# A change to a kernel

A Trainium2 kernel in raw Bass. Each change is traced through the code before it is run; then its result is given, and at the end why.

## The inputs

From the reference program:

~~~python
D_MODEL = 1024
BATCH = 1
SEQ = 1024
DEPTH = 1
D_MIX = D_MODEL
D_A = D_MIX // 2
D_B = D_MIX - D_A
CHUNK = 128
H_A = 4
HD_A = D_A // H_A
H_B = 4
HD_B = D_B // H_B
CONV_W = 31
D_FF = 4 * D_MODEL
IN_COLS = 2 * D_A + 2 * D_B
EPS = 1e-6
DEPTH_2 = 2
N_A_LAYERS = DEPTH_2 // 2
N_B_LAYERS = DEPTH_2 - N_A_LAYERS
QB = 128
DA_HEAD_DIM = 64
DA_HEADS = D_MODEL // (2 * DA_HEAD_DIM)
DA_QK = DA_HEADS * 2 * DA_HEAD_DIM
DA_V = DA_HEADS * 2 * DA_HEAD_DIM
DA_IN = 2 * DA_QK + DA_V + DA_V
LAMBDA_INIT = tuple(0.8 - 0.6 * math.exp(-0.3 * l) for l in range(N_A_LAYERS))
SB_HEAD_DIM = 64
SB_HEADS = D_MODEL // SB_HEAD_DIM
SB_W = SB_HEADS * SB_HEAD_DIM
SB_IN = SB_W + SB_W
ROPE_THETA = 500000.0
ROT_DIM = DA_HEAD_DIM // 4
RMS_EPS = 1e-6
_drawn_inputs = setup_inputs
def setup_inputs(seed=0):
    out = dict(first_inputs(seed))
    for name, value in second_inputs(seed + 1).items():
        if name != "x":
            out[name + "_2"] = value
    return out
def setup_inputs(seed=0):
    import zlib
    import numpy as np
    out = dict(_drawn_inputs(seed))
    spreads = {}
    factors = {'sgu_ln_g': 3.856,
     'sgu_ln_b': 8.0,
     'conv_ln_b': 4.939,
     'a_norm_2': 4.021,
     'a_q_norm_2': 8.0,
     'a_k_norm_2': 8.0,
     'a_lq1_2': 7.542,
     'a_lk1_2': 5.4,
     'a_lk2_2': 4.772,
     'a_subln_2': 6.245,
     'kv_norm_2': 7.005,
     'b_norm_2': 7.102}
    for name, (base, spread) in spreads.items():
        noise = np.random.default_rng([zlib.crc32(name.encode()), seed]).standard_normal(out[name].shape)
        drawn = base * np.exp(spread * noise) if base else spread * noise
        out[name] = __import__('jax').numpy.asarray(drawn.astype(out[name].dtype))
    for name, factor in factors.items():
        out[name] = (out[name] * factor).astype(out[name].dtype)
    return out
~~~

## The kernel

This version passes the check below. Parts that the changes do not touch are left out, as marked.

~~~python
import math
from contextlib import ExitStack
import concourse.bass as bass
from concourse import mybir
F32 = mybir.dt.float32
F16 = mybir.dt.float16
BF16 = mybir.dt.bfloat16
I32 = mybir.dt.int32
ALU = mybir.AluOpType
ACT = mybir.ActivationFunctionType
AX = mybir.AxisListType
P = 128
S = 1024
D = 1024
NT = S // P
# ... lines 16 to 31 left out
    def up(self, *key, by=1):
        self.n += by
        self.value[key] = self.n
        return self.sem, by
    def at(self, *key):
        return self.sem, self.value.get(key, 1)
# ... lines 38 to 40 left out
    def then_inc(self, sem, by):
        return self
# ... lines 43 to 45 left out
    def wait_ge(self, sem, value):
        if sem and self.passed.get(sem.name, 0) < value:
            self.passed[sem.name] = value
            if self.engine:
                self.engine.wait_ge(sem, value)
    def matmul(self, *a, **k):
        return self.engine.matmul(*a, **k) if self.engine else Nothing()
    def transpose(self, *a):
        return self.engine.transpose(*a) if self.engine else Nothing()
    def dma_start(self, *a):
        return self.engine.dma_start(*a) if self.engine else Nothing()
    def activation(self, *a, **k):
        return self.engine.activation(*a, **k) if self.engine else Nothing()
# ... lines 59 to 76 left out
    def tensor_reduce(self, *a, **k):
        return self.engine.tensor_reduce(*a, **k) if self.engine else Nothing()
# ... lines 79 to 86 left out
class Banks:
    def __init__(self, ps):
        self.aps = [ps[:, 512 * i:512 * i + 512] for i in range(8)]
        self.turn, self.place, self.held, self.before, self.emptied = 0, {}, {}, {}, {}
# ... lines 91 to 93 left out
    def take(self, key):
        i = self.among[self.turn % len(self.among)]
        self.turn += 1
        return self.take_at(key, i)
    def take_at(self, key, i):
        self.place[key], self.before[key] = i, self.held.get(i)
        self.held[i] = key
        return self.aps[i]
# ... lines 102 to 104 left out
        up = signal.up(*mark)
        for key in keys:
# ... lines 107 to 138 left out
def block_kernel(nc, A):
    ctx = ExitStack()
    with ctx:
# ... lines 142 to 144 left out
        def sig(name):
            if name not in signals:
                signals[name] = Signal(ctx.enter_context(nc.semaphore("s_" + name)))
            return signals[name]
        R0 = sb("R0", [P, 8192])
# ... lines 150 to 152 left out
        RG = sb("RG", [P, 16384])
        WS = RG[:, 8192:16384]
        ident = sb("ident", [P, P])
# ... lines 156 to 172 left out
        lamt = sb("lamt", [P, 8])
        st = sb("st", [P, 64])
        rs = sb("rs", [P, 64])
        dg = sb("dg", [P, 4, P])
# ... lines 177 to 182 left out
        epst = sb("epst", [P, 1])
        PS = ctx.enter_context(nc.psum_tensor("PS", [P, 4096], F32))
        banks = Banks(PS)
# ... lines 186 to 190 left out
        def col(i, n=1):
            return scl[:, i:i + n]
# ... lines 193 to 200 left out
        def w_slot(i):
            s = tile_slot(i)
            return RG[:, 4096 * s + 4096:4096 * s + 8192].bitcast(F16)
        def w_wide(i):
            return TILES[i][1] is None
        def w_half(i, s):
            return w_slot(i)[:, 4096 * s:4096 * s + 4096].rearrange("p (k n) -> p k n", k=4 if w_wide(i) else 8)
        def w_raw(i):
            return RG[:, 12288:16384] if i == 1 else RG[:, 0:4096]
        def w_source(i):
            name, c, rows = TILES[i]
            w = A[name][0] if len(A[name].shape) == 3 else A[name]
            w = w[rows:rows + 512, :] if c is None else w[:, c:c + 512]
# ... lines 214 to 219 left out
        HT = R0[:, :].bitcast(F16).rearrange("p (t s k q) -> p t s k q", t=8, s=2, k=8)
# ... lines 221 to 249 left out
        sgt = [dg[:, :, :].rearrange("p t q -> p (t q)"), OV[:, 1024:1536]]
# ... lines 251 to 254 left out
        gated_abs = R0[:, 6144:8192].bitcast(F16).rearrange("p (j n) -> p j n", j=8)
        gated_sums = mx[:, 16:24]
        MH = [a.bitcast(F16).rearrange("p (s k n) -> p s k n", s=2, k=4) for a in (R3[:, 0:4096], R2[:, 0:4096])]
# ... lines 258 to 262 left out
        FH = [R3[:, 4096 * i:4096 * i + 4096].bitcast(F16).rearrange("p (s k n) -> p s k n", s=2, k=4)
# ... lines 264 to 271 left out
        QT = R2[:, :].bitcast(F16).rearrange("p (t s k q) -> p t s k q", t=8, s=2, k=8)
        KTt = R3[:, 0:8192].bitcast(F16).rearrange("p (s k n) -> p s k n", s=2, k=8)
        VV = view_kt(R1)
        def qkb(u):
            return (R3[:, 4096:6144] if u < 16 else R1[:, 0:2048])[:, 512 * (u % 4):512 * (u % 4) + 512]
        GG = R0[:, :].rearrange("p (t d) -> p t d", t=8)
# ... lines 278 to 283 stand in the diff
        Q2 = R3[:, 0:8192].bitcast(F16).rearrange("p (s k n) -> p s k n", s=2, k=8)
        EB = [WS[:, 1024 * i:1024 * i + 1024] for i in range(4)]
        EC = [WS[:, 4096 + 1024 * i:5120 + 1024 * i] for i in range(3)]
# ... lines 287 to 317 left out
        sb_groups = [(i, [*range(h, h + n, 2), *range(h + 1, h + n, 2)]) for i in range(NT)
                     for n in [(8, 4, 2, 2, 1, 1, 1, 1)[i]] for h in range(0, 16, n)]
        sb_last = {i: max(u for u, (j, _) in enumerate(sb_groups) if j == i) for i in range(NT)}
# ... lines 321 to 326 left out
        def sb_scores(u):
            i, hs = sb_groups[u]
            z = PS[:, 1024 * (u % 3):1024 * (u % 3) + len(hs) * sb_pitch(i)]
            return z.rearrange("p (h k) -> p h k", h=len(hs))[:, :, 0:width(i)]
        def by_head(buffer, u):
            i, hs = sb_groups[u]
# ... lines 333 to 335 left out
        def sb_halves(u):
            i, hs = sb_groups[u]
# ... lines 338 to 344 left out
        def tensor(e):
            full = sig("bank_full")
            def product_t(i, m, n, rhs, key, bank=None, ready=None):
                b = banks.take(key) if bank is None else banks.take_at(key, bank)
                e.wait_ge(*sig("weight").at(i))
                e.wait_ge(*banks.free(key))
                last = 3 if w_wide(i) else 7
                for k in range(last + 1):
                    if ready:
                        e.wait_ge(*ready(k))
                    for ws, hs in ((0, 0), (0, 1), (1, 0)):
                        mm = e.matmul(b, w_half(i, ws)[:, k, 128 * m:128 * m + 128], rhs(k, n, hs),
# ... lines 357 to 364 stand in the diff
                    if ready:
                        e.wait_ge(*ready(k))
                    for hs, ws in ((0, 0), (0, 1), (1, 0)):
                        mm = e.matmul(b, h_lhs(k, t, hs), w_half(i, ws)[:, k, :],
                                      start=(k == 0 and ws + hs == 0), stop=(k == 7 and hs == 1))
                mm.then_inc(*full.up(*key))
                last_product[i] = key
            def bound(i):
                b = banks.take(("bound", i))
# ... lines 374 to 383 left out
            def sums(name, n):
                b = banks.take(("sums", name, n))
# ... lines 386 to 392 left out
            def spread(*key):
                b = banks.take(("spread",) + key)
                e.wait_ge(*sig("diagonal").at(*key))
                e.wait_ge(*banks.free(("spread",) + key))
                e.matmul(b, ones[:, :], dg[:, :, :].rearrange("p t q -> p (t q)"),
                         start=True, stop=True).then_inc(*full.up("spread", *key))
            def tokens(name, n, X, places, ks=range(8)):
                for k in ks:
                    b = banks.take_at((name, n, k), places[k])
                    e.wait_ge(*banks.free((name, n, k)))
                    for t in range(4):
                        mm = e.transpose(b[:, 128 * t:128 * t + 128], X(t)[:, 128 * k:128 * k + 128], ident[:, :])
# ... lines 405 to 408 left out
            def tokens_turned():
                e.wait_ge(*sig("diagonal").at("tokens"))
                for k in range(8):
                    b = banks.take_at(("ht", 0, k), k)
                    e.wait_ge(*banks.free(("ht", 0, k)))
                    for t in range(4):
                        mm = e.matmul(b[:, 128 * t:128 * t + 128], X0[:, t, 128 * k:128 * k + 128], dg[:, t, :],
                                      start=True, stop=True)
                    mm.then_inc(*full.up("ht", 0, k))
            def first_values():
                out = [banks.take_at(("val", m, 0), m) for m in range(2)]
# ... lines 420 to 429 left out
                for m in range(2):
                    for k in range(8):
                        e.wait_ge(*(sig("weight").at(0, k // 2) if k < 6 else sig("weight").at(0)))
# ... lines 433 to 440 left out
            b = banks.take(("cols",))
            e.wait_ge(*sig("rows_in").at("all"))
            e.wait_ge(*banks.free(("cols",)))
            e.transpose(b[:, 0:60], rows_t, ident[0:60, 0:60]).then_inc(*full.up("cols"))
# ... lines 445 to 452 left out
            for m in range(4):
# ... lines 454 to 456 left out
                if m == 0:
                    b = banks.take_at(("taps",), 7)
                    e.wait_ge(*sig("small_in").at("all"))
                    e.wait_ge(*banks.free(("taps",)))
                    e.transpose(b[:, 0:124], taps_t, ident[0:124, 0:124]).then_inc(*full.up("taps"))
                product_t(0, m, 1, h_rhs, ("val", m, 1), places[m][1], ready=h_ready("norm1", 1))
                product_t(1, m, 1, h_rhs, ("gate", m, 1), places[m][2])
            for c in range(3):
                b = banks.take_at(("line", c), (4, 5, 1)[c])
# ... lines 466 to 525 left out
            def centre_spread(mi):
                for n in range(2):
                    key = ("spread", "mix", n, mi)
                    b = banks.take_at(key, banks.place[("cent", 3, 0)]) if (mi, n) == (3, 1) else banks.take(key)
# ... lines 530 to 533 left out
            def out_part(part, n, c, mi, ks=range(4)):
                key = ("out", part, n, c, mi)
                i = 4 + c
                if 0 in ks:
                    b = banks.take(key)
                    e.wait_ge(*sig("weight").at(i))
# ... lines 540 to 587 left out
            def up(c):
                for z, (mi, n) in enumerate(half_first):
                    if c == 0 and z == 1:
                        sums("norm2", 1)
                    if c == 0 and z == 2:
                        spread("norm2", 1)
                    product_t(UP[c], mi, n, h_rhs, ("up", c, mi, n), ready=h_ready("norm2", n))
# ... lines 595 to 612 left out
            def qk_turn(u):
                b = banks.take(("qt", u))
                e.wait_ge(*sig("rotated").at(u))
                e.wait_ge(*banks.free(("qt", u)))
                for h in range(4):
                    mm = e.transpose(b[:, 128 * h:128 * h + 128], qkb(u)[:, 128 * h:128 * h + 128], ident[:, :])
                mm.then_inc(*full.up("qt", u))
            for u, (which, c, t) in enumerate(qk_units):
# ... lines 621 to 627 left out
                product_n(22 + 2 * which + c, t, ("qk", u), ready=h_ready("a_norm_2", t // 4))
                if u > 2:
                    qk_turn(u - 3)
            for c in range(2):
                for t in range(NT):
                    feed(26 + c, t + 1)
# ... lines 634 to 644 stand in the diff
                e.wait_ge(*banks.free(("ot", i, g)))
                for k in range(4):
                    at = 512 * g + 128 * k
                    mm = e.transpose(b[:, 128 * k:128 * k + 128], GG[:, i, at:at + 128], ident[:, :])
# ... lines 649 to 651 left out
            def scores(u):
                i, hs = da_groups[u]
                w = width(i)
                for c in range(2):
                    for q in range(0, da_width(u), 512):
                        banks.take_at(("za", u, c, q), da_bank(u, c) + q // 512)
                        e.wait_ge(*banks.free(("za", u, c, q)))
                for x, h in enumerate(hs):
                    z = [da_scores(u, c)[:, w * x:w * x + w] for c in range(2)]
                    for q in range(0, w, 512):
                        n = min(512, w - q)
                        for a, b in ((0, 0), (0, 1), (1, 0)):
                            for c in range(2):
                                pr = slice(64 * c, 64 * c + 64)
                                e.matmul(z[c][:, q:q + n], QT[pr, i, a, h, :], KTt[pr, b, h, q:q + n],
                                         start=(a + b == 0), stop=(a == 1))
                    mm = [e.matmul(z[c][:, w - 128:w], identb[:, :], maskb[:, :], start=False, stop=True,
                                   skip_group_check=True) for c in range(2)]
                for c in range(2):
                    mm[c].then_inc(*full.up("za", u, c))
            def turn_a(v, part):
                if 0 <= v < N and part < len(halves(da_width(v))):
                    s, at, n = halves(da_width(v))[part]
                    b = banks.take_at(("ta", v, s), 6)
# ... lines 676 to 686 stand in the diff
                    v = u - 3
                    i, hs = da_groups[v]
                    for x, h in enumerate(hs):
                        if h % 4 == 0:
                            banks.take_at(("pva", i, h // 4), 7)
# ... lines 692 to 701 left out
                for x in {N: range(4), N + 1: range(4, 8)}.get(u, ()):
# ... lines 703 to 714 left out
            for c in range(2):
                for z, (mi, n) in enumerate(half_first if c == 0 else tile_first):
# ... lines 717 to 720 left out
                    product_t(32 + c, mi, n, h_rhs, ("k2", c, mi, n), ready=h_ready("kv_norm_2", n))
            for t in range(NT):
                for c in range(2):
                    product_n(34 + c, t, ("v2", c, t))
                if t == 4:
                    spread("b_norm_2", 0)
            for c in range(2):
                for z, (mi, n) in enumerate(half_first if c == 0 else tile_first):
                    if c == 0 and z == 0:
                        spread("b_norm_2", 1)
                    product_t(36 + c, mi, n, h_rhs, ("q2", c, mi, n), ready=h_ready("b_norm_2", n))
            for t in range(NT):
                for c in range(2):
                    product_n(38 + c, t, ("g2", t, c))
            def gate_turn(i):
                for g in range(2):
                    b = banks.take(("gt", i, g))
                    e.wait_ge(*sig("g_gated").at(i, g))
                    e.wait_ge(*banks.free(("gt", i, g)))
                    for k in range(4):
                        at = 512 * g + 128 * k
                        mm = e.transpose(b[:, 128 * k:128 * k + 128], GG[:, i, at:at + 128], ident[:, :])
# ... lines 743 to 745 left out
            def scores(groups):
                items = []
                for u in groups:
                    i, hs = sb_groups[u]
                    for q in range(0, len(hs) * sb_pitch(i), 512):
                        banks.take_at(("zb", u, q), 2 * (u % 3) + q // 512)
                        e.wait_ge(*banks.free(("zb", u, q)))
                    n, z = len(hs), sb_scores(u)
                    order = [x for y in range(n // 2) for x in (y, y + n // 2)] or [0]
                    items += [(u, i, hs[x], z[:, x, :]) for x in order]
                for two in range(0, len(items), 2):
                    pair = items[two:two + 2]
                    w = width(pair[0][1])
                    for q in range(0, w, 512):
                        n = min(512, w - q)
                        for a, b in ((0, 0), (0, 1), (1, 0)):
                            for u, i, h, z in pair:
                                pr = slice(64 * (h % 2), 64 * (h % 2) + 64)
                                e.matmul(z[:, q:q + n], Q2[pr, a, h // 2, 128 * i:128 * i + 128],
                                         K2[pr, b, h // 2, q:q + n], start=(a + b == 0), stop=(a == 1))
                    for u, i, h, z in pair:
                        mm = e.matmul(z[:, w - 128:w], identb[:, :], maskb[:, :], start=False, stop=True,
                                      skip_group_check=True)
                        if two + 2 >= len(items) or len(groups) == 2:
                            if u != groups[0] or len(groups) == 1 or len(pair) == 2:
                                last = mm
                                done.append((u, last))
                for u in groups:
                    [mm for v, mm in done if v == u][-1].then_inc(*full.up("zb", u))
                done.clear()
            done = []
            N = len(sb_groups)
            scores([0])
            for u in range(N + 2):
                if u + 1 < N:
                    if sb_groups[u + 1][0] < 4:
                        scores([u + 1])
                    elif u % 2:
                        scores([u + 1, u + 2])
                for part in range(2):
                    if 1 <= u < N + 1 and part < len(sb_halves(u - 1)):
                        v = u - 1
                        s, at, n = sb_halves(v)[part]
                        b = banks.take_at(("tb", v, s), 6)
# ... lines 790 to 827 left out
        def vector(e):
            full, step = sig("bank_full"), sig("dve_step")
            def measure(i):
                e.wait_ge(*sig("raw1" if i == 1 else "raw").at(i))
                e.tensor_reduce(w_col(i, 0), w_raw(i), AX.X, ALU.max,
                                apply_absolute_value=True).then_inc(*sig("w_peak").up(i))
# ... lines 834 to 852 left out
            def convert(i):
                factor(i)
                convert_low(i)
            def first_peak(j):
                e.wait_ge(*(sig("raw").at(0, 1) if j else sig("raw0").at(0, 0)))
                up = sig("w_peak").up(0) if j else step.up()
                e.tensor_reduce(w_col(0, j), w_raw(0)[:, 2048 * j:2048 * j + 2048], AX.X, ALU.max,
                                apply_absolute_value=True).then_inc(*up)
# ... lines 861 to 876 left out
            def convert_low(i):
                e.wait_ge(*sig("w_high").at(i))
                s = w_slot(i)
                low_half(s[:, 0:4096], s[:, 4096:8192], w_raw(i), w_col(i, 2)).then_inc(*sig("weight").up(i))
# ... lines 881 to 887 left out
            def scale(i, inv, j=0):
                e.wait_ge(*sig("weight").at(i))
# ... lines 890 to 903 left out
            def normalize(name, n, X, raw, ks=range(8)):
                e.wait_ge(*full.at("spread", name, n))
                b = banks.ap(("spread", name, n))
                for k in ks:
# ... lines 908 to 910 left out
                    e.scalar_tensor_tensor(raw(k), X[:, k, cols512(n)], gain(name, k), b, ALU.mult, ALU.mult).then_inc(*up)
# ... lines 912 to 930 left out
            e.memset(epst[:, :], EPS).then_inc(*sig("constants").up("eps"))
# ... lines 932 to 936 left out
            e.tensor_reduce(scl[:, 6:12], cols[:, 0:48].rearrange("p (g k) -> p g k", g=6), AX.X, ALU.max,
                            apply_absolute_value=True)
            e.tensor_reduce(scl[:, 24:26], cols[:, 52:60].rearrange("p (g k) -> p g k", g=2), AX.X, ALU.max,
                            apply_absolute_value=True).then_inc(*sig("gain_peak").up())
# ... lines 941 to 1015 left out
            for j in range(3):
                e.tensor_copy(bias_part, bias).then_inc(*step.up())
                e.wait_ge(*step.last())
                if j == 0:
                    e.tensor_scalar(bias_parts, bias_part, ident[0:3, 0:1], None, ALU.mult).then_inc(*step.up())
# ... lines 1021 to 1067 left out
            e.tensor_tensor_reduce(LB0[:, 256:320], LB0[:, 256:320], LB0[:, 320:384], 1.0, 0.0, ALU.mult, ALU.add,
                                   lamt[:, 1:2]).then_inc(*sig("lambda_sums").up())
            def attention_gains():
                e.wait_ge(*sig("lambda_exp").at())
                e.tensor_scalar(lamt[:, 4:5], lamt[:, 3:4], -LAM0, None, ALU.add).then_inc(*step.up())
                e.wait_ge(*step.last())
                e.tensor_tensor(lamt[:, 5:6], lamt[:, 4:5], lamt[:, 2:3], ALU.subtract).then_inc(*step.up())
                for g, j in ((qg, 0), (kg, 1)):
                    e.tensor_reduce(col(116 + j), g, AX.X, ALU.max, apply_absolute_value=True).then_inc(*step.up())
# ... lines 1077 to 1122 left out
            e.tensor_copy(identb[:, :], ident[:, :]).then_inc(*sig("constants").up("identity"))
            run_taps(1)
            e.wait_ge(*sig("gated_sum").at(3, 1))
            e.tensor_reduce(col(86), gated_sums, AX.X, ALU.max).then_inc(*sig("gated_peak").up())
# ... lines 1127 to 1161 left out
            def out_scale(part, c):
                if part:
                    e.wait_ge(*sig("weight").at(4 + c))
# ... lines 1165 to 1224 left out
            def up(c):
                for z in range(8):
                    if c == 0 and z == 1:
                        inverse("norm2", 1)
                        diagonal(("norm2", 0), ("norm2", 1), 4)
                    if c == 0 and z in (2, 3):
                        normalize("norm2", 1, XT, lambda k: SQ2n[:, k, :], range(4 * z - 8, 4 * z - 4))
                    feed(UP[c], z + 1)
                    if z == 0:
                        h_scale(UP[c], "norm2")
                    for y in range(z + 1) if c == 0 and z == 3 else [z] if c or z > 3 else []:
                        ff_square(c, y)
                e.wait_ge(*sig("ff_square").last())
                e.tensor_reduce(col(112 + c % 2), col(96 + 8 * (c % 2), 8), AX.X,
                                ALU.max).then_inc(*sig("ff_peak").up(c))
# ... lines 1240 to 1300 left out
            def qk_norm(u):
# ... lines 1302 to 1309 left out
                e.tensor_reduce(oss[:, 0:8], g3(sqb), AX.X, ALU.add).then_inc(*sig("qk_sum").up(u))
# ... lines 1311 to 1354 left out
            def gate_peak(t):
                e.wait_ge(*sig("gg_gain").at(t))
                e.tensor_reduce(col(32 + t), GG[:, t, :], AX.X, ALU.max, apply_absolute_value=True).then_inc(*step.up())
            for t in range(NT):
                if t == 0:
                    h_scale(28, "a_norm_2")
                    h_scale(29, "a_norm_2")
                    measure(30)
                if t == 2:
# ... lines 1364 to 1370 stand in the diff
                o3 = GG[:, i, :].rearrange("p (h e) -> p h e", h=8)
                e.wait_ge(*sig("o_rs").at(i // 4))
                e.tensor_tensor(o3, o3, r3, ALU.mult).then_inc(*sig("o_gated_dve").up(i))
# ... lines 1374 to 1393 left out
            def top(u, sides):
# ... lines 1395 to 1406 left out
                e.tensor_reduce(out, z, AX.X, ALU.max, negate=True).then_inc(*sig("top_a").up(u, sides[-1]))
            N = len(da_groups)
            for u in range(N + 4):
                if u < da_first:
                    top(u, (0, 1))
                elif u < N:
                    top(u, (0,))
                    top(u, (1,))
                if 1 <= u < N + 1:
# ... lines 1416 to 1422 stand in the diff
                    e.wait_ge(*step.last())
                    e.scalar_tensor_tensor(ro, l_sum(0, i, hs[0], n), lamt[:, 5:6], ri, ALU.mult,
                                           ALU.mult).then_inc(*step.up())
                    e.wait_ge(*step.last())
                    for x in range(n):
                        ax = a[:, w * x:w * x + w]
                        join = e.scalar_tensor_tensor(ax, a2[:, w * x:w * x + w], ro[:, x:x + 1], ax, ALU.mult, ALU.add)
                    join.then_inc(*sig("joined_a").up(v))
                if 3 <= u < N + 3 and da_groups[u - 3][1][-1] % 4 == 3:
                    i, hs = da_groups[u - 3]
                    g = hs[-1] // 4
                    gg = GG[:, i, cols512(g)]
# ... lines 1435 to 1437 left out
                    e.wait_ge(*sig("o_square").at(i, g))
                    e.tensor_tensor(gg, banks.ap(("pva", i, g)), gg, ALU.mult).then_inc(
# ... lines 1440 to 1455 stand in the diff
                    finish_start(0)
                if u == da_first + 8:
# ... lines 1458 to 1460 left out
                for x in {N: range(4), N + 1: range(4, 8)}.get(u, ()):
# ... lines 1462 to 1483 left out
            for c in range(2):
# ... lines 1485 to 1492 left out
                e.wait_ge(*sig("weight").at(32 + c))
# ... lines 1494 to 1505 left out
            for c in range(2):
# ... lines 1507 to 1512 left out
                e.wait_ge(*sig("weight").at(36 + c))
# ... lines 1514 to 1533 left out
            N = len(sb_groups)
            for u in range(N + 3):
                if u >= 3:
                    i, hs = sb_groups[u - 3]
                    if hs[-1] % 8 == 7:
                        g = hs[-1] // 8
                        gg = GG[:, i, cols512(g)]
                        e.wait_ge(*full.at("pvb", i, hs[-1]))
                        e.wait_ge(*sig("bank_act").at("g2", i, 1))
                        e.tensor_tensor(gg, banks.ap(("pvb", i, g)), gg, ALU.mult).then_inc(
                            *banks.empty([("pvb", i, g)], sig("g_gated"), i, g))
                if u < N:
                    i, hs = sb_groups[u]
# ... lines 1547 to 1552 left out
                if u < N:
                    i, hs = sb_groups[u]
# ... lines 1555 to 1558 left out
                    e.tensor_tensor(eb, eb, ec, ALU.mult).then_inc(*sig("joined_b").up(u))
                if u - 1 in sb_pieces:
                    s = w_slot(40)
# ... lines 1562 to 1572 stand in the diff
            for c in range(2):
                for t in range(NT):
                    cc = col(96 + 2 * t + c)
                    e.wait_ge(*sig("weight").at(40 + c))
# ... lines 1577 to 1587 left out
                    if (c, t) == (0, 3):
                        convert(41)
        def scalar(e):
            full = sig("bank_full")
            def convert(i):
                e.wait_ge(*sig("w_factor").at(i))
                j = {40: 39, 41: 37, 31: 28}.get(i, i - 3)
                if j >= 0:
                    e.wait_ge(*full.at(*last_product.get(j, ())))
                if i == 31:
                    e.wait_ge(*full.at("pva", NT - 1, 7))
                    e.wait_ge(*sig("joined_a").at(len(da_groups) - 1))
                if i == 41:
                    e.wait_ge(*full.at("pvb", NT - 1, 15))
                    e.wait_ge(*sig("joined_b").at(len(sb_groups) - 1))
                e.activation(w_slot(i)[:, 0:4096], w_raw(i), ACT.Copy, scale=w_col(i, 2)).then_inc(*sig("w_high").up(i))
            def feed(i, use):
                if (i, use) in CONVERT:
                    convert(CONVERT[i, use])
            def square(name, n, k, X, ready):
                e.wait_ge(*ready)
                for j in range(2 if name == "final" else 1):
# ... lines 1610 to 1612 left out
                    e.activation(squares_at(name, n, k, j), X[:, k, cols512(n)], ACT.Square, scale=scale_).then_inc(
                        *sig("square").up(name, n, k, j))
            def root(name, n):
                e.wait_ge(*full.at("sums", name, n))
                e.wait_ge(*sig("constants").at("eps"))
                e.activation(st[:, 4 * n:4 * n + 4], banks.ap(("sums", name, n))[:, 0:4], ACT.Sqrt, bias=epst[:, 0:1],
                             scale=1.0 / D).then_inc(*banks.empty([("sums", name, n)], sig("root"), name, n))
            def normalize(name, n, raw, ks=range(8), ready=None):
                if ready:
                    e.wait_ge(*ready)
# ... lines 1623 to 1629 left out
            def total(i):
                e.wait_ge(*sig("raw1" if i == 1 else "raw").at(i))
                if i == 2:
                    e.wait_ge(*sig("weight").at(1))
                if 3 <= i < 7:
                    e.wait_ge(*full.at(*last_product.get(i - 3, ())))
                out = R3[:, 0:2048].bitcast(F16) if i == 7 else w_slot(i)[:, 0:4096]
                if i == 7:
                    e.wait_ge(*full.at("out", 0, 1, 1, 3))
                e.activation(out, w_raw(i), ACT.Abs, accum_out=w_col(i, 0)).then_inc(*sig("w_sum").up(i))
            e.dma_start(ident[:, :], A["c_ident"]).then_inc(*sig("ident_in").up(by=16))
            e.wait_ge(*sig("constants").at("eps"))
            e.activation(lamt[:, 6:7], epst[:, 0:1], ACT.Sqrt)
# ... lines 1643 to 1646 left out
            def tokens_root(n):
                for t in range(4 * n, 4 * n + 4):
# ... lines 1649 to 1651 left out
                    e.activation(XS[:, t % 4, :], X0[:, t, :], ACT.Square, accum_out=mx[:, t:t + 1]).then_inc(
# ... lines 1653 to 1655 left out
                e.activation(st[:, 4 * n:4 * n + 4], mx[:, 4 * n:4 * n + 4], ACT.Sqrt, bias=epst[:, 0:1],
# ... lines 1657 to 1702 left out
            e.activation(lamt[:, 2:4], lamt[:, 0:2], ACT.Exp).then_inc(*sig("lambda_exp").up())
# ... lines 1704 to 1717 left out
            e.activation(st[:, 16:24], bna[:, :, 1], ACT.Sqrt, bias=epst[:, 0:1]).then_inc(*sig("v_root").up())
# ... lines 1719 to 1733 left out
            for h in range(4):
                for n in range(2):
                    e.wait_ge(*sig("bank_dve").at("sgu", h, n))
                    e.activation(gated_abs[:, 2 * h + n, :], MIX[:, h, cols512(n)], ACT.Abs,
                                 accum_out=gated_sums[:, 2 * h + n:2 * h + n + 1]).then_inc(*sig("gated_sum").up(h, n))
# ... lines 1739 to 1808 left out
            def up(c):
                for z in range(8):
                    if c == 0 and z == 1:
                        root("norm2", 1)
                    if c == 0 and z in (2, 3):
                        normalize("norm2", 1, lambda k: SQ2n[:, k, :], range(4 * z - 8, 4 * z - 4))
                    feed(UP[c], z + 1)
                    for y in range(z + 1) if c == 0 and z == 3 else [z] if c or z > 3 else []:
                        ff_relu(c, y)
                    if c == 0 and z == 4:
                        total(7)
# ... lines 1820 to 1825 left out
            def final_roots(n):
                c = 4 * n
                e.wait_ge(*full.at("sums", "final", n))
                e.activation(st[:, c:c + 4], banks.ap(("sums", "final", n))[:, 0:4], ACT.Sqrt, bias=epst[:, 0:1],
                             scale=1.0 / D).then_inc(*sig("final_root").up(n))
                e.wait_ge(*sig("bank_dve").at("final", n))
                e.activation(st[:, 8 + c:12 + c], st[:, 16 + c:20 + c], ACT.Sqrt, bias=epst[:, 0:1],
# ... lines 1833 to 1863 left out
            def qk_square(u):
# ... lines 1865 to 1872 left out
                e.activation(orr[:, 0:8], oss[:, 0:8], ACT.Sqrt, bias=epst[:, 0:1], scale=1.0 / 64).then_inc(
# ... lines 1874 to 1898 left out
            for c in range(2):
                for t in range(NT):
# ... lines 1901 to 1903 left out
                    e.wait_ge(*sig("spilled").at())
                    e.wait_ge(*full.at("vv", c, t))
# ... lines 1906 to 1920 stand in the diff
                e.wait_ge(*full.at("ot", i, 1))
                e.activation(HT[:, i, 0, 4 * g:4 * g + 4, :], banks.ap(key).rearrange("p (k q) -> p k q", k=4),
# ... lines 1923 to 1928 left out
            def turned(v, part):
                if 0 <= v < N and part < len(halves(da_width(v))):
                    s, at, n = halves(da_width(v))[part]
                    e.wait_ge(*full.at("ta", v, s))
                    if v >= 2:
                        i, hs = da_groups[v - 2]
                        e.wait_ge(*full.at("pva", i, hs[-1]))
                    e.copy(AT[v % 2][:, at:at + n], banks.ap(("ta", v, s))[:, 0:n]).then_inc(
                        *banks.empty([("ta", v, s)], sig("turned_a"), v, s))
# ... lines 1938 to 1944 stand in the diff
                if c == 1 and u >= 3:
                    e.wait_ge(*sig("joined_a").at(u - 3))
# ... lines 1947 to 1953 left out
                for x, h in enumerate(hs):
                    j = da_scale(u, c, x)
                    ex = e.activation(out[:, w * x:w * x + w], da_scores(u, c)[:, w * x:w * x + w], ACT.Exp,
                                      bias=mx[:, j:j + 1], scale=ssc, accum_out=l_sum(c, i, h))
# ... lines 1958 to 1963 stand in the diff
                if 3 <= u < N + 3 and da_groups[u - 3][1][-1] % 4 == 3:
                    i, hs = da_groups[u - 3]
# ... lines 1966 to 1968 left out
                    if (i, g) != (0, 0):
                        e.wait_ge(*(sig("o_sum").at(i, 0) if g else sig("o_sum").at(i - 1, 1)))
# ... lines 1971 to 1977 stand in the diff
                    finish_high(x // 2, x % 2)
            finish_root(1)
            convert(31)
# ... lines 1981 to 2026 left out
            for t in range(NT):
                for c in range(2):
# ... lines 2029 to 2031 left out
                    e.activation(GG[:, t, cols512(c)], banks.ap(key), ACT.Silu, scale=w_scale(38 + c)).then_inc(
# ... lines 2033 to 2040 left out
            def turned(v, part):
                if 0 <= v < N and part < len(sb_halves(v)):
                    s, at, n = sb_halves(v)[part]
                    e.wait_ge(*full.at("tb", v, s))
                    if v >= 2:
                        i, hs = sb_groups[v - 2]
# ... lines 2047 to 2054 stand in the diff
                    e.wait_ge(*full.at("zb", u))
                    e.wait_ge(*sig("zsc").at(1))
                    if u >= 3:
# ... lines 2058 to 2060 left out
                turned(u - 2, 1)
                if u < N:
                    if u >= 4:
                        e.wait_ge(*full.at("tb", u - 4, 1))
# ... lines 2065 to 2070 stand in the diff
                    e.activation(piece(w_slot(40), u), piece(w_raw(40), u), ACT.Copy, scale=w_col(40, 2)).then_inc(
                        *sig("w_high").up(40, u))
            gate_high(0)
            gate_high(1)
            for c in range(2):
                for t in range(NT):
# ... lines 2077 to 2083 left out
                    if (c, t) == (0, 3):
                        convert(41)
        def gpsimd(e):
# ... lines 2087 to 2122 left out
            def up(c):
                for z in range(8):
                    feed(UP[c], z + 1)
                e.wait_ge(*sig("ff_peak").at(c))
                across(col(121 + c % 2), col(112 + c % 2)).then_inc(*sig("ff_top").up(c))
# ... lines 2128 to 2163 left out
            for t in range(NT):
                gg = GG[:, t, :].rearrange("p (h e) -> p h e", h=8)
                e.wait_ge(*sig("bank_act").at("gg", t, 1))
                e.tensor_tensor(gg, gg, subln.rearrange("p (o e) -> p o e", o=1).broadcast_to([P, 8, P]),
                                ALU.mult).then_inc(*sig("gg_gain").up(t))
            def finish_tile(i):
                r3 = rs[:, 32 + 8 * (i % 4):40 + 8 * (i % 4)].rearrange("p (h o) -> p h o", o=1).broadcast_to([P, 8, P])
                o3 = GG[:, i, :].rearrange("p (h e) -> p h e", h=8)
# ... lines 2172 to 2193 left out
            for i in range(NT):
                e.wait_ge(*sig("g_peak").at(i))
                across(col(32 + i), col(24 + i)).then_inc(*sig("g_top").up(i))
            measure(41)
        def sync(e):
            def load(i):
# ... lines 2200 to 2205 stand in the diff
                if t == 4:
                    for j in range(2):
                        e.dma_start(w_raw(0)[:, 2048 * j:2048 * j + 2048].rearrange("p (k n) -> p k n", k=4),
# ... lines 2209 to 2227 left out
            e.wait_ge(*sig("bank_full").at("za", len(da_groups) - 1, 1))
# ... lines 2229 to 2232 left out
            e.wait_ge(*sig("bank_full").at("zb", len(sb_groups) - 1))
# ... lines 2234 to 2279 left out
    row, col = i[:, None], i[None, :]
# ... lines 2281 to 2308 left out
~~~

## The check

Each version is built for the chip and then run in the instruction-level simulator with its race detector on. The run must end, and the outputs must be finite and agree with the reference within bounds. A version can fail by a data race, a semaphore race, a deadlock, NaN or inf, wrong values, a read of memory that it has not written, or a refusal by the build. The simulator fills memory that was never written with NaN and refuses most reads of bytes that still belong to an earlier tile.

## Change 1, to the kernel above

~~~diff
--- before.py
+++ after.py
@@ -278,6 +278,10 @@
         EA = [WS[:, 1024 * i:1024 * i + 1024] for i in range(4)]
         E2 = [WS[:, 4096 + 1024 * i:5120 + 1024 * i] for i in range(3)]
         AT = [OV[:, 0:1024], WS[:, 7168:8192]]
+        def ea(u):
+            return RG[:, 512 * u:512 * u + 512] if u < 4 else EA[u % 4]
+        def e2(u):
+            return RG[:, 2048 + 512 * u:2560 + 512 * u] if u < 3 else E2[u % 3]
         X3 = view_kt(R3)
         K2 = R1[:, :].bitcast(F16).rearrange("p (s k n) -> p s k n", s=2, k=8)
         V2 = view_kt(R2)
@@ -357,8 +361,8 @@
                                       start=(k == 0 and ws + hs == 0), stop=(k == last and ws == 1))
                 mm.then_inc(*full.up(*key))
                 last_product[i] = key
-            def product_n(i, t, key, ready=None):
-                b = banks.take(key)
+            def product_n(i, t, key, ready=None, bank=None):
+                b = banks.take(key) if bank is None else banks.take_at(key, bank)
                 e.wait_ge(*sig("weight").at(i))
                 e.wait_ge(*banks.free(key))
                 for k in range(8):
@@ -634,11 +638,11 @@
                     product_n(26 + c, t, ("vv", c, t))
                     if c == 0 and t < 3:
                         qk_turn(29 + t)
-            for t in range(NT):
+            for t in range(NT - 1):
                 if t == 2:
                     bound(30)
                 for c in range(2):
-                    product_n(28 + c, t, ("gg", t, c))
+                    product_n(28 + c, t, ("gg", t, c), bank=6 + c if t == NT - 2 else None)
             def finish_turn(i, g, bank=None):
                 b = banks.take(("ot", i, g)) if bank is None else banks.take_at(("ot", i, g), bank)
                 e.wait_ge(*sig("o_gated_pool").at(i) if i < 4 or i == 7 else sig("o_gated_dve").at(i))
@@ -676,11 +680,16 @@
                     e.wait_ge(*sig("joined_a").at(v))
                     e.wait_ge(*banks.free(("ta", v, s)))
                     for x in range(0, n, 128):
-                        mm = e.transpose(b[:, x:x + 128], EA[v % 4][:, at + x:at + x + 128], ident[:, :])
+                        mm = e.transpose(b[:, x:x + 128], ea(v)[:, at + x:at + x + 128], ident[:, :])
                     mm.then_inc(*full.up("ta", v, s))
             N = len(da_groups)
-            for u in range(N + 3):
-                if u < N:
+            scores(0)
+            scores(1)
+            product_n(28, NT - 1, ("gg", NT - 1, 0), bank=6)
+            scores(2)
+            product_n(29, NT - 1, ("gg", NT - 1, 1), bank=7)
+            for u in range(2, N + 3):
+                if 3 <= u < N:
                     scores(u)
                 turn_a(u - 2, 0)
                 if u >= 3:
@@ -1364,7 +1373,7 @@
                     factor(30)
                 if t == 3:
                     convert_low(30)
-                if t < NT - 1:
+                if t < NT - 2:
                     gate_peak(t)
             def finish_tile(i):
                 r3 = rs[:, 32 + 8 * (i % 4):40 + 8 * (i % 4)].rearrange("p (h o) -> p h o", o=1).broadcast_to([P, 8, P])
@@ -1416,7 +1425,7 @@
                     v = u - 1
                     i, hs = da_groups[v]
                     w, n = width(i), len(hs)
-                    a, a2 = EA[v % 4], E2[v % 3]
+                    a, a2 = ea(v), e2(v)
                     ri, ro = oss[:, 8 * (v % 2):8 * (v % 2) + n], oss[:, 8 * (v % 2) + 4:8 * (v % 2) + 4 + n]
                     e.wait_ge(*sig("exp").at(v, 1))
                     e.reciprocal(ri, l_sum(1, i, hs[0], n)).then_inc(*step.up())
@@ -1440,16 +1449,18 @@
                         *banks.empty([("pva", i, g)], sig("o_out"), i, g))
                     e.tensor_reduce(oss2[:, c0:c0 + 4], sqb.rearrange("p (h e) -> p h e", h=4), AX.X,
                                     ALU.add).then_inc(*sig("o_sum").up(i, g))
-                if u == 3:
+                if u == 4:
+                    gate_peak(NT - 2)
+                if u == 5:
                     gate_peak(NT - 1)
                     e.wait_ge(*step.last())
                     e.tensor_reduce(col(123), col(32, 8), AX.X, ALU.max).then_inc(*sig("o_peak").up())
-                if 8 <= u < 12:
-                    j = u - 8
+                if 16 <= u < 20:
+                    j = u - 16
                     e.wait_ge(*sig("raw").at(31))
                     e.tensor_reduce(col(112 + j), w_raw(31)[:, 1024 * j:1024 * j + 1024], AX.X, ALU.max,
                                     apply_absolute_value=True).then_inc(*step.up())
-                if u == 12:
+                if u == 20:
                     e.wait_ge(*step.last())
                     e.tensor_reduce(w_col(31, 0), col(112, 4), AX.X, ALU.max).then_inc(*sig("w_peak").up(31))
                 if u == da_first + 5:
@@ -1562,11 +1573,6 @@
                     e.wait_ge(*sig("w_high").at(40, u - 1))
                     low_half(piece(s, u - 1), piece(s[:, 4096:8192], u - 1), piece(w_raw(40), u - 1), w_col(40, 2)).then_inc(
                         *(sig("weight").up(40) if u - 1 == sb_pieces[-1] else step.up()))
-                if u >= 3 and sb_groups[u - 3][1][-1] == 15:
-                    i = sb_groups[u - 3][0]
-                    e.wait_ge(*sig("g_gated").at(i, 1))
-                    e.tensor_reduce(col(24 + i), GG[:, i, :], AX.X, ALU.max,
-                                    apply_absolute_value=True).then_inc(*sig("g_peak").up(i))
             for i in range(2):
                 gate_factor(i)
                 gate_low(i)
@@ -1906,15 +1912,18 @@
                     e.wait_ge(*sig("w_scale").at(26 + c, 0))
                     e.activation(VV[:, t, cols512(c)], banks.ap(("vv", c, t)), ACT.Copy, scale=w_scale(26 + c)).then_inc(
                         *banks.empty([("vv", c, t)], sig("bank_act"), "vv", c, t))
-            for t in range(NT):
-                if t == 3:
-                    convert(30)
+            def gate_silu(t):
                 for c in range(2):
                     key = ("gg", t, c)
-                    e.wait_ge(*full.at("gg", t, 1))
+                    e.wait_ge(*full.at("gg", t, c))
                     e.wait_ge(*sig("w_scale").at(28 + c, 0))
                     e.activation(GG[:, t, cols512(c)], banks.ap(key), ACT.Silu, scale=w_scale(28 + c)).then_inc(
                         *banks.empty([key], sig("bank_act"), *key))
+            for t in range(NT - 1):
+                if t == 3:
+                    convert(30)
+                gate_silu(t)
+            e.activation(lamt[:, 7:8], epst[:, 0:1], ACT.Exp).then_inc(*sig("table").up())
             def finish_high(i, g):
                 key = ("ot", i, g)
                 e.wait_ge(*sig("o_factor").at())
@@ -1938,7 +1947,7 @@
             def exp(u, c):
                 i, hs = da_groups[u]
                 w = width(i)
-                out = EA[u % 4] if c == 0 else E2[u % 3]
+                out = ea(u) if c == 0 else e2(u)
                 e.wait_ge(*sig("top_a").at(u, c) if u >= da_first else sig("top_a").at(u, 1))
                 if c == 0 and u >= 4:
                     e.wait_ge(*full.at("ta", u - 4, halves(da_width(u - 4))[-1][0]))
@@ -1958,6 +1967,8 @@
                 ex.then_inc(*banks.empty(held, sig("exp"), u, c))
             N = len(da_groups)
             for u in range(N + 4):
+                if u == 0:
+                    e.wait_ge(*sig("weight").at(30))
                 if u < N:
                     exp(u, 0)
                 turned(u - 2, 1)
@@ -1971,7 +1982,13 @@
                     e.activation(sqb, bo, ACT.Square).then_inc(*sig("o_square").up(i, g))
                 if u < N:
                     exp(u, 1)
-                turned(u - 1, 0)
+                if u == 2:
+                    gate_silu(NT - 1)
+                    e.wait_ge(*sig("table").at())
+                    e.activation(lamt[:, 7:8], epst[:, 0:1], ACT.Exp)
+                    turned(0, 0)
+                if u >= 2:
+                    turned(u - 1, 0)
                 if u == da_first + 5:
                     finish_root(0)
                 for x in {N: range(4), N + 1: range(4, 8)}.get(u, ()):
@@ -2047,8 +2064,12 @@
                         e.wait_ge(*full.at("pvb", i, hs[-1]))
                     e.copy(AT2[v % 2][:, at:at + n], banks.ap(("tb", v, s))[:, 0:n]).then_inc(
                         *banks.empty([("tb", v, s)], sig("turned_b"), v, s))
+            def gate_sum(i):
+                e.wait_ge(*sig("g_gated").at(i, 1))
+                e.activation(dg[:, :, :].rearrange("p t q -> p (t q)").bitcast(F16), GG[:, i, :], ACT.Abs,
+                             accum_out=col(24 + i)).then_inc(*sig("g_peak").up(i))
             N = len(sb_groups)
-            for u in range(N + 2):
+            for u in range(N + 4):
                 if u < N:
                     i, hs = sb_groups[u]
                     g, held = hs[0] // 8, [("zb", u, q) for q in range(0, len(hs) * sb_pitch(i), 512)]
@@ -2065,6 +2086,8 @@
                     e.activation(by_head(EB[u % 4], u), sb_scores(u), ACT.Sigmoid, scale=zsc[:, g:g + 1]).then_inc(
                         *banks.empty(held, sig("beta"), u))
                 turned(u - 1, 0)
+                if u >= 4 and sb_groups[u - 4][1][-1] == 15:
+                    gate_sum(sb_groups[u - 4][0])
                 if u in sb_pieces:
                     e.wait_ge(*sig("w_factor").at(40))
                     e.wait_ge(*full.at(*last_product.get(39, ())))
@@ -2200,6 +2223,9 @@
                 name = "raw1" if i == 1 else "raw"
                 if i > 1:
                     e.wait_ge(*sig("weight").at(0 if i == 2 else i - 1))
+                if i == 31:
+                    e.wait_ge(*sig("bank_full").at("ta", 3, 0))
+                    e.wait_ge(*sig("joined_a").at(2))
                 e.dma_start(w_raw(i).rearrange("p (k n) -> p k n", k=4 if w_wide(i) else 8),
                             w_source(i)).then_inc(*sig(name).up(i, by=16))
             for t in range(NT):
~~~

### Trace

1. Hunks in order.
 - New `ea(u)`, `e2(u)`: RG[0:2048] for u<4 and RG[2048:3584] for u<3, otherwise `EA`/`E2` in `WS`.
 - `product_n` gains `bank`.
 - The gg loop stops at tile 6, with tile 6 in banks 6 and 7.
 - `turn_a` reads `ea(v)`.
 - Tensor: `scores(0..2)` are hoisted, with gg tile 7 between them in banks 6 and 7, and the loop starts at 2.
 - Vector: `gate_peak(6)` and `gate_peak(7)` move to u=4 and u=5, the peak of weight 31 moves to u=16..20, and the join uses `ea`/`e2`.
 - The vector `g_peak` reduce is removed.
 - Scalar: `gate_silu(t)` waits `full.at("gg", t, c)` where it was `("gg", t, 1)`. A table warm-up is added, as are a wait on weight 30, gate tile 7 and `turned(0,0)` at u=2, and `gate_sum` through `dg`.
 - Sync: load 31 waits for "ta" 3 and joined 2.

2. `ea`/`e2` storage. `w_raw(i)` for i≠1 is RG[0:4096], and the new ranges end at 3584. Could raw weight 30 still be read there? `convert_low(30)` reads it and raises `weight` 30. Scalar waits for that at u=0 before `exp(0,0)`, and the same wait covers scalar's own high-half read, since `convert_low(30)` waits for `w_high` 30 before it raises `weight` 30. That closes the entry.

3. Exit from that region: load 31 overwrites it. The last transpose of `ea(3)` raises "ta" (3, 0) if group 3 has one part, and the last reader of `e2(2)` raises `joined_a` 2. Both are waited for. The group list is left out. A part covers at most one 512-column bank, and the first groups (w=128, then 256) fit one bank per side if they are cut to 512. No printed line contradicts this.

4. `WS` still holds weights for the late products. Does anything write `EA`, `E2` or `AT[1]` before gg tile 7 has read its weights? `exp(4,0)` waits for "ta" 0, which is issued after both products, and the Trainium skill's TensorE page states that matmuls complete in program order. `exp(3,1)` into `E2[0]` and `turned(1,0)` into `AT[1]` follow `gate_silu(7)` on scalar, whose c=1 half waits for gg (7,1). Ordered.

5. Banks 6 and 7. gg (7,0) takes bank 6 after gg (6,0), and gg (7,1) takes bank 7 after gg (6,1); `banks.free` waits for their Silu. "ta" (0) then takes bank 6 after gg (7,0), freed by `gate_silu(7)` at scalar u=2. Deadlock? Scalar u=2 needs za 2 and its tops, then gg (7,0) and gg (7,1), all issued before `turn_a(0,0)`. `turned(1,0)` needs `turn_a(1,0)` at tensor u=3, after `scores(3)`, whose banks `exp(0)` freed. No cycle.

6. The changed wait in `gate_silu`. The old line was `e.wait_ge(*full.at("gg", t, 1))` for both c: the first half was not evacuated until the second product had finished. Why? The destination is `GG[:, t, cols512(c)]`, with `GG = R0[:, :].rearrange("p (t d) -> p t d", t=8)`. Also `HT = R0[:, :].bitcast(F16).rearrange("p (t s k q) -> p t s k q", t=8, s=2, k=8)`. R0 has 8192 fp32, so tile t of `GG` is fp32 1024t to 1024t+1023. Tile t of `HT` is 2048 fp16, the same 4096 bytes. `GG[:, t, 0:512]` is 2048 bytes, exactly `HT[:, t, 0, :, :]`, the high half for all eight k.

7. Does the second product read `HT`? `product_n` reads `h_lhs(k, t, hs)` for hs 0 and 1, all k, on every call, whatever the column block. The definition of `h_lhs` is left out. In this phase, though, R1 holds `VV`, R2 holds `QT` and R3 holds `KTt`, so the normalized input of q, k, v and gate cannot live in those. R0 has the matching [t, s, k, q] layout. `finish_turn` and the scalar copy back into `HT[:, i, 0, ...]` treat `HT` and `GG` as one place as well, with the wait on "ot" (i,1) before the first write. So gg (t,1) reads the bytes that the Silu of gg (t,0) overwrites.

8. Trip t=0. PE issues 24 matmuls for gg (0,0), whose last raises bank_full to a value v. It then issues 24 for gg (0,1), raising v+1. Scalar at c=0 waits for v and `w_scale` (28,0), then writes R0[0:512]. Matmuls of gg (0,1) read `HT[:, 0, 0, k, :]` with nothing between. Does another wait cover it? The product waits only for weight 29 and its own bank; scalar waits for nothing reaching v+1 before the write. `wait_ge` skips only values already passed, and v+1 was not passed.

9. A middle trip, t=3: `convert(30)` waits on `last_product[27]`, a vv product issued before all gg products, so it does not cover gg (3,1). Trip t=6 has the same shape in banks 6 and 7.

10. The last trip, t=7: `gate_silu(7)` runs after `exp(2,1)`, which implies `scores(2)`, issued before gg (7,1). Its c=0 write to R0[7168:7680] therefore also runs unordered beside gg (7,1), which reads that tile. Eight trips share the fault.

11. Remaining places, briefly. The `gate_peak` moves still wait for `gg_gain`, and col 32..39 is complete before the maximum. The max of `GG` became a sum of absolutes in `g_peak`; it is an upper bound on the peak, so it costs some fp16 range rather than overflowing. `gate_sum` writes 1024 fp16 into `dg`, whose 512 fp32 have equal bytes; the loop runs to N+3, so the last group is handled. The weight 31 peak at u=16..20 must precede its factor, apparently at `da_first + 9`, a line not printed.

12. Weighing: the storage, bank and queue changes close. The relaxed wait lets ScalarE overwrite the stationary operand of the sibling product, unordered on every schedule. The forecast is a data race in SBUF between the Silu write and the matmul reads. Wrong values could follow from it, but the race detector should meet it first.

Verdict before the run: it fails with a data race (chance of passing: 5 in 100).

### Result

The version failed with a data race.

~~~text
RaceCondition: Single-core race (core 0)
WRITE(R0) without proper synchronization with prior op READ(R0) which is PE instruction #5821, but this WRITE is only synchronized with PE instructions through #5819.
Prior Instruction I-13347 :  PE Matmult out=[dt.float32@PS_set+512:[[4096, 128], [1, 512]]] in=[dt.float16@RG_set+28672:[[32768, 128], [1, 512]], dt.float16@R0_set:[[16384, 128], [1, 128]]] start_tensor_calc=False stop_tensor_calc=False tile_size=(128, 128) tile_position=(0, 0) 
Current Instruction I-1108 : ACT Activation wait:S[s_w_scale]>=29 out=[dt.float32@R0_set:[[8192, 128], [1, 512]]] in=[dt.float32@PS_set:[[4096, 128], [1, 512]], 0, dt.float32@scl_set+53:[[128, 128], [1, 1]], 0] func=ActivationFunctionType.Silu  update:S[s_bank_act]++1
~~~

## Trying a fix

Steps 6 to 8 found this. ACT writes `GG[:, 0, 0:512]` at `R0_set`, synchronized through PE #5819; #5821 reads `HT` tile 0 there, into bank 1 (`PS_set+512`), as gg (0,1)'s second k=0 matmul, low weights at `RG_set+28672`. Both halves need the ("gg", t, 1) wait.

~~~diff
--- before.py
+++ after.py
@@ -1916,5 +1916,5 @@
                 for c in range(2):
                     key = ("gg", t, c)
-                    e.wait_ge(*full.at("gg", t, c))
+                    e.wait_ge(*full.at("gg", t, 1))
                     e.wait_ge(*sig("w_scale").at(28 + c, 0))
                     e.activation(GG[:, t, cols512(c)], banks.ap(key), ACT.Silu, scale=w_scale(28 + c)).then_inc(
~~~

The helper serves all eight tiles, so each first half is now written only after both products have read the tile. For tile 7, gg (7,1) needs bank 7 from the Silu of gg (6,1), not the Silu of gg (7,0), so the wait closes no cycle. The remaining risks are faults hidden behind the first: the reused `RG` ranges, the left-out group list, and `gate_sum`, which replaces a maximum by a sum and writes fp16 into `dg`. Chance of passing: 84 in 100.

The patched version passed the check.

The run confirms that the restored wait ends the race, and no second fault showed; the patched version was not run on a chip. It cures the fault and adds no order beyond what the shared bytes need. It gives up one line of the change, the overlap of a tile's first Silu with its second product, for all eight tiles. The buffer, bank and `gate_sum` hunks passed together; no run tested any of them alone.

## Why change 1 failed

The rule that decides the case is that a write must be ordered after every read of the bytes it replaces, including reads through another view. It applies here because the two printed views, `GG` and `HT`, share the bytes of R0. The Trainium skill's architecture page adds that engines order only through semaphores and that unsynchronised access is a real hazard.

Before the change, one wait on the second product protected both Silus of a tile, because TensorE completes its matmuls in program order. A chip would likely be harmed: one Silu can overwrite high halves that later k still reads (not run).

The trace in hindsight. Step 6 decided it by asking why the old wait named half 1 and matching the bytes of `GG` and `HT`; step 8 then set out the order of the two products that the message bears out. Step 7 inferred that `h_lhs` reads R0 although its definition is left out; the message confirms it with its `R0_set` operand. Step 3 assumed group widths, step 5 assumed which banks `scores(3)` takes, and step 11 guessed where the factor of weight 31 stands; those lines are left out. The patched version keeps the `ea`/`e2` buffers, the bank 6 and 7 placement, the place of `scores(3)` and `gate_sum`, so the check accepts them together. Step 10's race at tile 7 was not reported separately, and the restored wait covers it too.

To carry over. When a wait is narrowed from the last product of a tile to the matching one, check whether the output that it guards shares bytes, through the same view or another, with anything that the later product still reads.
